# A change to a kernel

A Trainium2 kernel in Tile. Each change is traced through the code before it is run; then its result is given, and at the end why.

## The reference

~~~python
import jax, jax.numpy as jnp
from jax import lax
import numpy as np
D_MODEL = 2048
BATCH = 1
SEQ = 512
DEPTH = 1
CHUNK = 64
N_MIXERS = 2
EPS = 1e-6
SSM_EXPAND = 2
D_INNER = SSM_EXPAND * D_MODEL
SSM_HEADDIM = 64
SSM_HEADS = D_INNER // SSM_HEADDIM
SSM_GROUPS = 8
SSM_HEADS_PER_GROUP = SSM_HEADS // SSM_GROUPS
SSM_STATE = 128
SSM_CONV = 4
SSD_CHUNK = CHUNK
CONV_DIM = D_INNER + 2 * SSM_GROUPS * SSM_STATE
SSM_IN = D_INNER + CONV_DIM + SSM_HEADS
DT_MIN = 1e-3
DT_MAX = 1e-1
POOL_EXPAND = 2
D_POOL = POOL_EXPAND * D_MODEL
POOL_WINDOWS = (2, 4, 8, 16)
POOL_GROUPS = len(POOL_WINDOWS)
POOL_GROUP_DIM = D_POOL // POOL_GROUPS
kernel_name = "hybrid_ssd_multiscale_pool_trunk"
def rmsnorm(x, g):
    xf = x.astype(jnp.float32)
    y = xf * lax.rsqrt(jnp.mean(xf * xf, axis=-1, keepdims=True) + EPS)
    return (y * g.astype(jnp.float32)).astype(x.dtype)
def causal_depthwise_conv(x, w, b):
    k_taps = w.shape[0]
    length = x.shape[1]
    xp = jnp.pad(x, ((0, 0), (k_taps - 1, 0), (0, 0)))
    y = b
    for k in range(k_taps):
        y = y + xp[:, k:k + length] * w[k]
    return y
def ssd_chunked_scan(xdt, a_dt, bm, cm):
    bsz, length, g, r, p = xdt.shape
    n = bm.shape[-1]
    n_chunks = length // SSD_CHUNK
    def to_chunks(t):
        t = t.reshape((bsz, n_chunks, SSD_CHUNK) + t.shape[2:])
        return jnp.moveaxis(t, 1, 0)
    mask = jnp.tril(jnp.ones((SSD_CHUNK, SSD_CHUNK), dtype=bool))[None, :, :, None, None]
    def step(state, inp):
        xc, ac, bc, cc = inp
        cs = jnp.cumsum(ac, axis=1)
        seg = cs[:, :, None] - cs[:, None, :]
        decay = jnp.exp(jnp.where(mask, seg, -jnp.inf))
        cb = jnp.einsum("blgn,bsgn->blsg", cc, bc)
        y_diag = jnp.einsum("blsg,blsgr,bsgrp->blgrp", cb, decay, xc)
        y_off = jnp.einsum("blgn,bgrpn,blgr->blgrp", cc, state, jnp.exp(cs))
        last = cs[:, -1]
        w_in = jnp.exp(last[:, None] - cs)
        new_state = state * jnp.exp(last)[..., None, None] + jnp.einsum(
            "bsgn,bsgr,bsgrp->bgrpn", bc, w_in, xc)
        return new_state, y_diag + y_off
    state0 = jnp.zeros((bsz, g, r, p, n), jnp.float32)
    _, ys = lax.scan(step, state0, (to_chunks(xdt), to_chunks(a_dt), to_chunks(bm), to_chunks(cm)))
    return jnp.moveaxis(ys, 0, 1).reshape(bsz, length, g, r, p)
def ssm_mixer(h, w_in, conv_w, conv_b, dt_bias, a_log, d_skip, norm_g, w_out):
    bsz, length, _ = h.shape
    g, r, p, n = SSM_GROUPS, SSM_HEADS_PER_GROUP, SSM_HEADDIM, SSM_STATE
    proj = h @ w_in
    z = proj[..., :D_INNER]
    xbc = proj[..., D_INNER:D_INNER + CONV_DIM]
    dt = proj[..., D_INNER + CONV_DIM:]
    xbc = jax.nn.silu(causal_depthwise_conv(xbc, conv_w, conv_b)).astype(jnp.float32)
    xs = xbc[..., :D_INNER].reshape(bsz, length, g, r, p)
    bm = xbc[..., D_INNER:D_INNER + g * n].reshape(bsz, length, g, n)
    cm = xbc[..., D_INNER + g * n:].reshape(bsz, length, g, n)
    dt = jax.nn.softplus(dt.astype(jnp.float32) + dt_bias.astype(jnp.float32))
    dt = dt.reshape(bsz, length, g, r)
    a = -jnp.exp(a_log.astype(jnp.float32)).reshape(g, r)
    y = ssd_chunked_scan(xs * dt[..., None], dt * a, bm, cm)
    y = y + d_skip.astype(jnp.float32).reshape(g, r, 1) * xs
    y = y.reshape(bsz, length, D_INNER) * jax.nn.silu(z.astype(jnp.float32))
    y = rmsnorm(y, norm_g)
    return y.astype(h.dtype) @ w_out
def pool_mixer(h, w_in, w_group, scale, w_out):
    bsz, length, _ = h.shape
    proj = h @ w_in
    u = proj[..., :D_POOL].astype(jnp.float32).reshape(bsz, length, POOL_GROUPS, POOL_GROUP_DIM)
    gate = proj[..., D_POOL:].astype(jnp.float32)
    cs = jnp.cumsum(u, axis=1)
    pos = jnp.arange(1, length + 1, dtype=jnp.int32)
    means = []
    for gi, win in enumerate(POOL_WINDOWS):
        c = cs[:, :, gi]
        shifted = jnp.pad(c, ((0, 0), (win, 0), (0, 0)))[:, :length]
        cnt = jnp.minimum(pos, win).astype(jnp.float32)[None, :, None]
        means.append((c - shifted) / cnt)
    mixed = jnp.stack(means, axis=2) - u
    mixed = jnp.einsum("blgc,gcd->blgd", mixed, w_group.astype(jnp.float32))
    mixed = mixed.reshape(bsz, length, D_POOL) * scale.astype(jnp.float32)
    y = mixed * jax.nn.silu(gate)
    return y.astype(h.dtype) @ w_out
def setup_inputs(seed: int = 0) -> dict:
    key = jax.random.key(seed)
    ks = jax.random.split(key, 20)
    n_a = (DEPTH + N_MIXERS - 1) // N_MIXERS
    n_b = DEPTH // N_MIXERS
    f32 = jnp.float32
    x = jax.random.normal(ks[0], (BATCH, SEQ, D_MODEL), f32)
    ln_g = 1.0 + 0.05 * jax.random.normal(ks[1], (DEPTH, D_MODEL), f32)
    final_g = 1.0 + 0.05 * jax.random.normal(ks[2], (D_MODEL,), f32)
    ssm_w_in = jax.random.normal(ks[3], (n_a, D_MODEL, SSM_IN), f32) * D_MODEL ** -0.5
    ssm_conv_w = jax.random.normal(ks[4], (n_a, SSM_CONV, CONV_DIM), f32) * SSM_CONV ** -0.5
    ssm_conv_b = 0.01 * jax.random.normal(ks[5], (n_a, CONV_DIM), f32)
    u_dt = jax.random.uniform(ks[6], (n_a, SSM_HEADS), f32)
    dt0 = jnp.exp(u_dt * (np.log(DT_MAX) - np.log(DT_MIN)) + np.log(DT_MIN))
    ssm_dt_bias = dt0 + jnp.log(-jnp.expm1(-dt0))
    ssm_a_log = jnp.log(jax.random.uniform(ks[7], (n_a, SSM_HEADS), f32, 1.0, 16.0))
    ssm_d = 1.0 + 0.1 * jax.random.normal(ks[8], (n_a, SSM_HEADS), f32)
    ssm_norm_g = 1.0 + 0.05 * jax.random.normal(ks[9], (n_a, D_INNER), f32)
    ssm_w_out = jax.random.normal(ks[10], (n_a, D_INNER, D_MODEL), f32) * D_INNER ** -0.5
    pool_w_in = jax.random.normal(ks[11], (n_b, D_MODEL, 2 * D_POOL), f32) * D_MODEL ** -0.5
    pool_w_group = jax.random.normal(ks[12], (n_b, POOL_GROUPS, POOL_GROUP_DIM, POOL_GROUP_DIM), f32) * POOL_GROUP_DIM ** -0.5
    pool_scale = 1.0 + 0.1 * jax.random.normal(ks[13], (n_b, D_POOL), f32)
    pool_w_out = jax.random.normal(ks[14], (n_b, D_POOL, D_MODEL), f32) * D_POOL ** -0.5
    return {"x": x, "ln_g": ln_g, "final_g": final_g,
            "ssm_w_in": ssm_w_in, "ssm_conv_w": ssm_conv_w, "ssm_conv_b": ssm_conv_b,
            "ssm_dt_bias": ssm_dt_bias, "ssm_a_log": ssm_a_log, "ssm_d": ssm_d,
            "ssm_norm_g": ssm_norm_g, "ssm_w_out": ssm_w_out,
            "pool_w_in": pool_w_in, "pool_w_group": pool_w_group,
            "pool_scale": pool_scale, "pool_w_out": pool_w_out}
def reference(x, ln_g, final_g, ssm_w_in, ssm_conv_w, ssm_conv_b, ssm_dt_bias, ssm_a_log,
              ssm_d, ssm_norm_g, ssm_w_out, pool_w_in, pool_w_group, pool_scale, pool_w_out):
    for i in range(DEPTH):
        j = i // N_MIXERS
        hn = rmsnorm(x, ln_g[i])
        if i % N_MIXERS == 0:
            x = x + ssm_mixer(hn, ssm_w_in[j], ssm_conv_w[j], ssm_conv_b[j], ssm_dt_bias[j],
                              ssm_a_log[j], ssm_d[j], ssm_norm_g[j], ssm_w_out[j])
        else:
            x = x + pool_mixer(hn, pool_w_in[j], pool_w_group[j], pool_scale[j], pool_w_out[j])
    return rmsnorm(x, final_g)
_drawn_inputs = setup_inputs
def setup_inputs(seed=0):
    import zlib
    import numpy as np
    out = dict(_drawn_inputs(seed))
    spreads = {}
    factors = {'ssm_conv_b': 5.767}
    for name, (base, spread) in spreads.items():
        noise = np.random.default_rng([zlib.crc32(name.encode()), seed]).standard_normal(out[name].shape)
        drawn = base * np.exp(spread * noise) if base else spread * noise
        out[name] = __import__('jax').numpy.asarray(drawn.astype(out[name].dtype))
    for name, factor in factors.items():
        out[name] = (out[name] * factor).astype(out[name].dtype)
    return out
~~~

## The kernel

This version passes the check below. Lines that stand in the diff are not repeated here, as marked.

~~~python
from contextlib import ExitStack
import numpy as np
import concourse.bass as bass
import concourse.tile as tile
from concourse import mybir
from concourse._compat import with_exitstack
from concourse.masks import make_identity
F32 = mybir.dt.float32
F32R = mybir.dt.float32r
AF = mybir.ActivationFunctionType
ALU = mybir.AluOpType
P = 128
L = 512
DM = 2048
KT = DM // P
DI = 4096
G = 8
H = 64
HD = 64
NC = L // P
UPG = 4
NU = G * UPG
EPS = 1e-6
@with_exitstack
# ... lines 25 to 35 stand in the diff
    Q.memset(tri, 1.0)
    Q.affine_select(out=tri, in_=tri, compare_op=ALU.is_ge, fill=0.0, base=0,
# ... lines 38 to 151 stand in the diff
        S.activation(t1, t1, AF.Exp, scale=-1.0)
        V.tensor_scalar(out=t2, in0=t1, scalar1=2.0, scalar2=None, op0=ALU.add)
# ... lines 154 to 160 stand in the diff
        V.scalar_tensor_tensor(out=q, in0=q, scalar=1.0, in1=t1, op0=ALU.add, op1=ALU.mult)
        V.tensor_scalar(out=t0, in0=t0, scalar1=0.0, scalar2=None, op0=ALU.max)
        V.scalar_tensor_tensor(out=dt, in0=q, scalar=2.0, in1=t0, op0=ALU.mult, op1=ALU.add)
# ... lines 164 to 186 stand in the diff
                        op0=ALU.mult, op1=ALU.add)
        for k in range(3):
            V.scalar_tensor_tensor(out=ca, in0=xr[:, k:k + L], scalar=convw[:, t, k:k + 1], in1=ca,
                                   op0=ALU.mult, op1=ALU.add)
        o = sp.tile([P, L], F32, name=name, bufs=bufs)
        S.activation(o, ca, AF.Silu)
        return o
    def split(src, shape, name, bufs=1):
        hi = sp.tile(shape, F32R, name=name + "h", bufs=bufs)
        lo = sp.tile(shape, F32R, name=name + "l", bufs=bufs)
        S.copy(out=hi, in_=src)
        V.tensor_tensor(out=lo, in0=src, in1=hi, op=ALU.subtract)
        return hi, lo
    def mm3(o, a, b, sa, sb):
# ... lines 201 to 236 stand in the diff
            for hh in range(2):
# ... lines 238 to 301 stand in the diff
                V.scalar_tensor_tensor(out=lo[:, j, :], in0=yr[:, j, :], scalar=ng[:, kk:kk + 1],
# ... lines 303 to 332 stand in the diff
        T.matmul(pssq[:, c:c + 1], sacc[:, c * P:(c + 1) * P], ones[:, 0:1], start=True, stop=True)
# ... lines 334 to 346 stand in the diff
    c = np.ascontiguousarray
    w = w_in[0]
    return {
        "x": c(x[0]),
        "xT": c(x[0].T.reshape(KT, P, L).transpose(1, 0, 2)),
        "lng": c(ln_g[0].reshape(KT, P).T),
        "fg": c(final_g),
        "wi": c(w[:, :10240].reshape(KT, P, 80, P).transpose(2, 1, 0, 3)),
        "wdt": c(w[:, 10240:].reshape(KT, P, H).transpose(1, 0, 2)),
        "convw": c(conv_w[0].reshape(4, 48, P).transpose(2, 1, 0)),
        "convb": c(conv_b[0].reshape(48, P).T),
        "dtb": c(dt_bias[0]),
        "alog": c(a_log[0]),
        "dskip": c(np.repeat(dsk[0], HD).reshape(NU, P).T),
        "ng": c(norm_g[0].reshape(NU, P).T),
        "wo": c(w_out[0].reshape(G, 4, P, 4, L).transpose(0, 3, 2, 1, 4)),
    }
def kernel(x, ln_g, final_g, ssm_w_in, ssm_conv_w, ssm_conv_b, ssm_dt_bias, ssm_a_log, ssm_d,
           ssm_norm_g, ssm_w_out, **unused):
    import concourse.bacc as bacc
    from concourse.bass_utils import run_bass_kernel_spmd
    arrays = layout(*[np.asarray(a) for a in (x, ln_g, final_g, ssm_w_in, ssm_conv_w, ssm_conv_b,
                                              ssm_dt_bias, ssm_a_log, ssm_d, ssm_norm_g, ssm_w_out)])
    nc = bacc.Bacc("TRN2", target_bir_lowering=False, num_devices=1)
    d = {n: nc.dram_tensor(f"in_{n}", a.shape, mybir.dt.from_np(a.dtype), kind="ExternalInput").ap()
         for n, a in arrays.items()}
    out = nc.dram_tensor("out", (L, DM), F32, kind="ExternalOutput").ap()
    with tile.TileContext(nc) as tc:
        mamba_layer(tc, d, out)
    r = run_bass_kernel_spmd(nc, [{f"in_{n}": a for n, a in arrays.items()}], core_ids=[0])
    return r.results[0]["out"].reshape(1, L, DM)
~~~

## The check

Each version is built for the chip and then run in the instruction-level simulator with its race detector on. The run must end, and the outputs must be finite and agree with the reference within bounds. A version can fail by a data race, a semaphore race, a deadlock, NaN or inf, wrong values, a read of memory that it has not written, or a refusal by the build. The simulator fills memory that was never written with NaN and refuses most reads of bytes that still belong to an earlier tile. Tile gives a tile its slot at its first write; tiles of one tag take their slots in the order in which the code first writes them, while other ready work may be reordered; a deadlock over slots is found when the kernel is built.

## Change 1, to the kernel above

~~~diff
--- before.py
+++ after.py
@@ -25,11 +25,114 @@
 def mamba_layer(ctx: ExitStack, tc: tile.TileContext, d: dict, out: bass.AP):
     nc = tc.nc
     V, S, T, Q = nc.vector, nc.scalar, nc.tensor, nc.gpsimd
+    sl = slice(None)
     const = ctx.enter_context(tc.tile_pool(name="const", bufs=1))
     wp = ctx.enter_context(tc.tile_pool(name="wp", bufs=3))
+    yp0 = ctx.enter_context(tc.tile_pool(name="yp0", bufs=2))
     dram = ctx.enter_context(tc.tile_pool(name="dram", bufs=1, space=bass.MemoryType.DRAM))
     def psum(name, bufs):
         return tc.tile_pool(name=name, bufs=bufs, space=bass.MemoryType.PSUM)
+    ps_mm = ctx.enter_context(psum("ps_mm", 2))
+    ph1 = ExitStack()
+    sp = ph1.enter_context(tc.tile_pool(name="ssd", bufs=1))
+    phx = ExitStack()
+    xp = phx.enter_context(tc.tile_pool(name="xhat", bufs=1, side="right"))
+    ps_tr = ph1.enter_context(psum("ps_tr", 2))
+    ps_yd = ph1.enter_context(psum("ps_yd", 1))
+    ps_yo = ph1.enter_context(psum("ps_yo", 1))
+    ps_st = ph1.enter_context(psum("ps_st", 1))
+    lng = const.tile([P, KT], F32, name="lng")
+    S.dma_start(lng, d["lng"])
+    def load_piece(src, shape, parts=1):
+        raw = wp.tile(shape, F32, name="raw", bufs=2)
+        n = shape[1] // parts
+        for i in range(parts):
+            nc.sync.dma_start(raw[:, i * n:(i + 1) * n, :], src[:, i * n:(i + 1) * n, :])
+        return raw
+    def split_piece(raw, shape, parts=1):
+        hi = wp.tile(shape, F32R, name="hi")
+        lo = wp.tile(shape, F32R, name="lo")
+        n = shape[1] // parts
+        for i in range(parts):
+            c = slice(i * n, (i + 1) * n)
+            S.copy(out=hi[:, c, :], in_=raw[:, c, :])
+            V.tensor_tensor(out=lo[:, c, :], in0=raw[:, c, :], in1=hi[:, c, :], op=ALU.subtract)
+        return hi, lo
+    def rsqrt_small(dst, ssq, pool, n, width, tag, bufs=1):
+        v = pool.tile([P, width], F32, name=f"{tag}_v", bufs=bufs)
+        V.tensor_scalar(out=v, in0=ssq, scalar1=1.0 / n, scalar2=EPS, op0=ALU.mult, op1=ALU.add)
+        r = pool.tile([P, width], F32, name=f"{tag}_r", bufs=bufs)
+        S.activation(r, v, AF.Sqrt)
+        V.reciprocal(r, r)
+        t = pool.tile([P, width], F32, name=f"{tag}_t", bufs=bufs)
+        V.tensor_tensor(out=t, in0=r, in1=r, op=ALU.mult)
+        V.tensor_tensor(out=t, in0=t, in1=v, op=ALU.mult)
+        V.tensor_scalar(out=t, in0=t, scalar1=-0.5, scalar2=1.5, op0=ALU.mult, op1=ALU.add)
+        V.tensor_tensor(out=dst, in0=r, in1=t, op=ALU.mult)
+    yscr = [dram.tile([P, UPG, L], F32, name=f"yscr{g}") for g in range(G)]
+    cscr = dram.tile([H, L], F32, name="cscr")
+    seq = [("B", 0), ("C", 0)]
+    for u in range(NU):
+        if u % UPG == UPG - 1 and u + 1 < NU:
+            seq += [("B", (u + 1) // UPG), ("C", (u + 1) // UPG)]
+        seq += [("x", u), ("z", u)]
+    tile_of = {"z": 0, "x": 32, "B": 64, "C": 72}
+    at = {s: i for i, s in enumerate(seq)}
+    WSH = [P, 8, P]
+    def w_src(n):
+        kind, i = seq[n // 2]
+        return d["wi"][tile_of[kind] + i, :, (n % 2) * 8:(n % 2) * 8 + 8, :]
+    xh = [xp.tile([P, L], F32R, name=f"xh{k}") for k in range(KT)]
+    xl = [xp.tile([P, L], F32R, name=f"xl{k}") for k in range(KT)]
+    sacc = const.tile([P, L], F32, name="sacc")
+    xr2 = [sp.tile([P, L + 3], F32, name=f"xr{i}") for i in range(2)]
+    def load_x(k2):
+        raw = sp.tile([P, 2, L], F32, name="csb", bufs=2)
+        nc.sync.dma_start(raw, d["xT"][:, 2 * k2:2 * k2 + 2, :])
+        return raw
+    def split_x(k2, raw):
+        for j in range(2):
+            k = 2 * k2 + j
+            S.activation(xh[k], raw[:, j, :], AF.Identity, scale=lng[:, k:k + 1])
+            V.scalar_tensor_tensor(out=xl[k], in0=raw[:, j, :], scalar=lng[:, k:k + 1],
+                                   in1=xh[k].bitcast(F32), op0=ALU.mult, op1=ALU.subtract)
+    def square_x(k2, raw):
+        sq = sp.tile([P, 2, L], F32, name="m")
+        Q.tensor_tensor(out=sq, in0=raw, in1=raw, op=ALU.mult)
+        for j in range(2):
+            if k2 == 0 and j == 0:
+                V.tensor_copy(out=sacc, in_=sq[:, 0, :])
+            else:
+                V.tensor_tensor(out=sacc, in0=sacc, in1=sq[:, j, :], op=ALU.add)
+    def mm_k(ps, w, k8, k):
+        hi, lo = w
+        T.matmul(ps, hi[:, k8, :], xh[k], start=k == 0, stop=False)
+        T.matmul(ps, hi[:, k8, :], xl[k], start=False, stop=False)
+        T.matmul(ps, lo[:, k8, :], xh[k], start=False, stop=k == KT - 1)
+    ps_bc = ps_yd.tile([P, 2, L], F32, name="yd")
+    w0 = {}
+    for k in range(KT):
+        if k % 8 == 0:
+            raws = {}
+            for t in range(2):
+                raws[t] = wp.tile(WSH, F32, name="raw", bufs=2)
+                w0[t] = (wp.tile(WSH, F32R, name="hi"), wp.tile(WSH, F32R, name="lo"))
+        if k % 4 == 0:
+            c = slice(k % 8, k % 8 + 4)
+            for t in range(2):
+                nc.sync.dma_start(raws[t][:, c, :], w_src(2 * t + k // 8)[:, c, :])
+                if t == 0:
+                    xraw = load_x(k // 2)
+            for t in range(2):
+                S.copy(out=w0[t][0][:, c, :], in_=raws[t][:, c, :])
+                V.tensor_tensor(out=w0[t][1][:, c, :], in0=raws[t][:, c, :], in1=w0[t][0][:, c, :], op=ALU.subtract)
+        elif k % 2 == 0:
+            xraw = load_x(k // 2)
+        if k % 2 == 0:
+            split_x(k // 2, xraw)
+            square_x(k // 2, xraw)
+        for t in range(2):
+            mm_k(ps_bc[:, t, :], w0[t], k % 8, k)
     ident = const.tile([P, P], F32, name="ident")
     make_identity(nc, ident)
     tri = const.tile([P, P], F32, name="tri")
@@ -38,114 +141,65 @@
                     pattern=[[1, P]], channel_multiplier=-1)
     ones = const.tile([P, P], F32, name="ones")
     Q.memset(ones, 1.0)
+    for x in xr2:
+        Q.memset(x[:, 0:3], 0.0)
     convw = const.tile([P, 48, 4], F32, name="convw")
     convb = const.tile([P, 48], F32, name="convb")
     dskip = const.tile([P, NU], F32, name="dskip")
     ng = const.tile([P, NU], F32, name="ng")
-    lng = const.tile([P, KT], F32, name="lng")
     dtb = const.tile([P, H], F32, name="dtb")
     expa = const.tile([P, H], F32, name="expa")
-    S.dma_start(lng, d["lng"])
     S.dma_start(convw, d["convw"])
     S.dma_start(convb, d["convb"])
     S.dma_start(dskip, d["dskip"])
     S.dma_start(ng, d["ng"])
     S.dma_start(dtb, d["dtb"].partition_broadcast(P))
     S.dma_start(expa, d["alog"].partition_broadcast(P))
-    def split_w(src, shape):
-        raw = wp.tile(shape, F32, name="raw")
-        nc.sync.dma_start(raw, src)
-        hi = wp.tile(shape, F32R, name="hi")
-        lo = wp.tile(shape, F32R, name="lo")
-        S.copy(out=hi, in_=raw)
-        V.tensor_tensor(out=lo, in0=raw, in1=hi, op=ALU.subtract)
-        return hi, lo
-    def rsqrt_small(dst, ssq, pool, n, width, tag):
-        v = pool.tile([P, width], F32, name=f"{tag}_v")
-        V.tensor_scalar(out=v, in0=ssq, scalar1=1.0 / n, scalar2=EPS, op0=ALU.mult, op1=ALU.add)
-        r = pool.tile([P, width], F32, name=f"{tag}_r")
-        S.activation(r, v, AF.Sqrt)
-        V.reciprocal(r, r)
-        t = pool.tile([P, width], F32, name=f"{tag}_t")
-        V.tensor_tensor(out=t, in0=r, in1=r, op=ALU.mult)
-        V.tensor_tensor(out=t, in0=t, in1=v, op=ALU.mult)
-        V.tensor_scalar(out=t, in0=t, scalar1=-0.5, scalar2=1.5, op0=ALU.mult, op1=ALU.add)
-        V.tensor_tensor(out=dst, in0=r, in1=t, op=ALU.mult)
-    yscr = [dram.tile([P, UPG, L], F32, name=f"yscr{g}") for g in range(G)]
-    cscr = dram.tile([H, L], F32, name="cscr")
-    ph1 = ExitStack()
-    sp = ph1.enter_context(tc.tile_pool(name="ssd", bufs=1))
-    xp = ph1.enter_context(tc.tile_pool(name="xhat", bufs=1, side="right"))
-    ps_mm = ph1.enter_context(psum("ps_mm", 2))
-    ps_tr = ph1.enter_context(psum("ps_tr", 2))
-    ps_yd = ph1.enter_context(psum("ps_yd", 1))
-    ps_yo = ph1.enter_context(psum("ps_yo", 1))
-    ps_st = ph1.enter_context(psum("ps_st", 1))
-    xh, xl = [], []
-    sacc = const.tile([P, L], F32, name="sacc")
-    for k2 in range(KT // 2):
-        raw = wp.tile([P, 2, L], F32, name="raw")
-        nc.sync.dma_start(raw, d["xT"][:, 2 * k2:2 * k2 + 2, :])
-        for j in range(2):
-            k = 2 * k2 + j
-            h = xp.tile([P, L], F32R, name=f"xh{k}")
-            lo = xp.tile([P, L], F32R, name=f"xl{k}")
-            S.activation(h, raw[:, j, :], AF.Identity, scale=lng[:, k:k + 1])
-            V.scalar_tensor_tensor(out=lo, in0=raw[:, j, :], scalar=lng[:, k:k + 1],
-                                   in1=h.bitcast(F32), op0=ALU.mult, op1=ALU.subtract)
-            xh.append(h)
-            xl.append(lo)
-            sq = sp.tile([P, L], F32, name="xr", bufs=2)
-            Q.tensor_tensor(out=sq, in0=raw[:, j, :], in1=raw[:, j, :], op=ALU.mult)
-            if k == 0:
-                V.tensor_copy(out=sacc, in_=sq)
-            else:
-                V.tensor_tensor(out=sacc, in0=sacc, in1=sq, op=ALU.add)
-    def proj(t):
-        ps = ps_mm.tile([P, L], F32, name="mm")
-        for half in range(2):
-            hi, lo = split_w(d["wi"][t, :, half * 8:half * 8 + 8, :], [P, 8, P])
-            for k8 in range(8):
-                k = half * 8 + k8
-                T.matmul(ps, hi[:, k8, :], xh[k], start=k == 0, stop=False)
-                T.matmul(ps, hi[:, k8, :], xl[k], start=False, stop=False)
-                T.matmul(ps, lo[:, k8, :], xh[k], start=False, stop=k == KT - 1)
-        return ps
-    pssq = ps_tr.tile([P, L], F32, name="tr")
-    for c in range(NC):
-        T.matmul(pssq[:, c:c + 1], sacc[:, c * P:(c + 1) * P], ones[:, 0:1], start=True, stop=True)
     rtok = const.tile([P, NC], F32, name="rtok")
-    rsqrt_small(rtok, pssq[:, 0:NC], const, DM, NC, "rx")
-    diag = sp.tile([P, NC, P], F32, name="xs", bufs=2)
-    for c in range(NC):
-        V.tensor_scalar(out=diag[:, c, :], in0=ident, scalar1=rtok[:, c:c + 1], scalar2=None, op0=ALU.mult)
-    prb = ps_tr.tile([P, L], F32, name="tr")
-    for c in range(NC):
-        T.matmul(prb[:, c * P:(c + 1) * P], ones, diag[:, c, :], start=True, stop=True)
     rbc = const.tile([P, L], F32, name="rbc")
-    V.tensor_copy(out=rbc, in_=prb)
+    def x_norm():
+        pssq = ps_tr.tile([P, L], F32, name="tr")
+        for c in range(NC):
+            T.matmul(pssq[:, c:c + 1], sacc[:, c * P:(c + 1) * P], ones[:, 0:1], start=True, stop=True)
+        rsqrt_small(rtok, pssq[:, 0:NC], const, DM, NC, "rx")
+        diag = sp.tile([P, NC, P], F32, name="xs", bufs=2)
+        for c in range(NC):
+            V.tensor_scalar(out=diag[:, c, :], in0=ident, scalar1=rtok[:, c:c + 1], scalar2=None, op0=ALU.mult)
+        def rest():
+            prb = ps_tr.tile([P, L], F32, name="tr")
+            for c in range(NC):
+                T.matmul(prb[:, c * P:(c + 1) * P], ones, diag[:, c, :], start=True, stop=True)
+            V.tensor_copy(out=rbc, in_=prb)
+        return rest
     dt = const.tile([P, NC, H], F32, name="dt")
     cs = const.tile([P, NC, H], F32, name="cs")
     win = const.tile([P, NC, H], F32, name="win")
     elast = const.tile([P, NC, H], F32, name="elast")
-    def dt_path():
-        wd = wp.tile([P, KT, HD], F32, name="raw")
-        nc.sync.dma_start(wd, d["wdt"])
-        wd2 = sp.tile([P, KT, P], F32R, name="m", bufs=1)
-        S.copy(out=wd2[:, :, 0:H], in_=wd)
-        V.tensor_tensor(out=wd2[:, :, H:P], in0=wd, in1=wd2[:, :, 0:H], op=ALU.subtract)
+    dts = {}
+    def dt_load():
+        wd = load_piece(d["wdt"], [P, KT, HD])
+        wa = [sp.tile([P, KT // 2, P], F32R, name=n) for n in ("msh", "msl")]
+        for i in range(2):
+            c = slice(i * 8, i * 8 + 8)
+            S.copy(out=wa[i][:, :, 0:H], in_=wd[:, c, :])
+            V.tensor_tensor(out=wa[i][:, :, H:P], in0=wd[:, c, :], in1=wa[i][:, :, 0:H], op=ALU.subtract)
+        dts["w"] = wa
+    def dt_mm():
         ps = ps_mm.tile([P, L], F32, name="mm")
         for k in range(KT):
-            T.matmul(ps, wd2[:, k, :], xh[k], start=k == 0, stop=False)
-            T.matmul(ps, wd2[:, k, :], xl[k], start=False, stop=k == KT - 1)
+            w = dts["w"][k // 8][:, k % 8, :]
+            T.matmul(ps, w, xh[k], start=k == 0, stop=False)
+            T.matmul(ps, w, xl[k], start=False, stop=k == KT - 1)
         dr = sp.tile([P, L], F32, name="xs", bufs=2)
         V.tensor_tensor(out=dr, in0=ps, in1=rbc, op=ALU.mult)
+        dts["r"] = dr
+    def dt_softplus():
         pt = ps_tr.tile([P, NC, P], F32, name="tr")
         for c in range(NC):
-            T.transpose(pt[:, c, :], dr[:, c * P:(c + 1) * P], ident)
-        t0 = sp.tile([P, NC, H], F32, name="dt0")
-        t1 = sp.tile([P, NC, H], F32, name="dt1")
-        t2 = sp.tile([P, NC, H], F32, name="dt2")
+            T.transpose(pt[:, c, :], dts["r"][:, c * P:(c + 1) * P], ident)
+        t0 = sp.tile([P, NC, H], F32, name="z", bufs=2)
+        t1 = sp.tile([P, NC, H], F32, name="y", bufs=2)
+        t2 = sp.tile([P, NC, H], F32, name="z", bufs=2)
         V.tensor_tensor(out=t0, in0=pt[:, :, 0:H], in1=dtb.unsqueeze(1).to_broadcast([P, NC, H]), op=ALU.add)
         V.tensor_tensor(out=t0, in0=pt[:, :, H:P], in1=t0, op=ALU.add)
         V.scalar_tensor_tensor(out=t1, in0=t0, scalar=-1.0, in1=t0, op0=ALU.mult, op1=ALU.max)
@@ -154,7 +208,7 @@
         V.reciprocal(t2, t2)
         V.tensor_tensor(out=t1, in0=t1, in1=t2, op=ALU.mult)
         V.tensor_tensor(out=t2, in0=t1, in1=t1, op=ALU.mult)
-        q = sp.tile([P, NC, H], F32, name="dt3")
+        q = sp.tile([P, NC, H], F32, name="y", bufs=2)
         V.tensor_scalar(out=q, in0=t2, scalar1=1.0 / 17, scalar2=None, op0=ALU.mult)
         for n in (15, 13, 11, 9, 7, 5, 3):
             V.scalar_tensor_tensor(out=q, in0=q, scalar=1.0 / n, in1=t2, op0=ALU.add, op1=ALU.mult)
@@ -164,23 +218,27 @@
         S.activation(expa, expa, AF.Exp)
         V.scalar_tensor_tensor(out=t1, in0=dt, scalar=-1.0, in1=expa.unsqueeze(1).to_broadcast([P, NC, H]),
                                op0=ALU.mult, op1=ALU.mult)
+        dts["a"] = t1
+    def dt_sums():
         pc = ps_tr.tile([P, NC, H], F32, name="tr")
-        T.matmul(pc, tri, t1, start=True, stop=True)
+        T.matmul(pc, tri, dts["a"], start=True, stop=True)
         V.tensor_copy(out=cs, in_=pc)
         pl = ps_tr.tile([P, NC, H], F32, name="tr")
-        T.matmul(pl, ones, t1, start=True, stop=True)
+        T.matmul(pl, ones, dts["a"], start=True, stop=True)
         S.activation(elast, pl, AF.Exp)
         V.tensor_tensor(out=win, in0=pl, in1=cs, op=ALU.subtract)
         S.activation(win, win, AF.Exp)
+    def dt_spread():
         pct = ps_tr.tile([H, NC, P], F32, name="tr")
         for c in range(NC):
             T.transpose(pct[:, c, :], cs[:, c, :], ident)
-        cst = sp.tile([H, L], F32, name="xs", bufs=2)
+        cst = sp.tile([H, L], F32, name="z", bufs=2)
         V.tensor_copy(out=cst, in_=pct.rearrange("h c l -> h (c l)"))
         nc.sync.dma_start(cscr, cst)
+    nconv = [0]
     def conv_silu(ps, t, name, bufs):
-        xr = sp.tile([P, L + 3], F32, name="xr", bufs=2)
-        Q.memset(xr[:, 0:3], 0.0)
+        xr = xr2[nconv[0] % 2]
+        nconv[0] += 1
         V.tensor_tensor(out=xr[:, 3:L + 3], in0=ps, in1=rbc, op=ALU.mult)
         ca = sp.tile([P, L], F32, name="ca")
         V.tensor_scalar(out=ca, in0=xr[:, 3:L + 3], scalar1=convw[:, t, 3:4], scalar2=convb[:, t:t + 1],
@@ -201,36 +259,67 @@
         T.matmul(o, a[0][sa], b[0][sb], start=True, stop=False)
         T.matmul(o, a[0][sa], b[1][sb], start=False, stop=False)
         T.matmul(o, a[1][sa], b[0][sb], start=False, stop=True)
-    sl = slice(None)
-    def unit(g, j, Bt, C, cbm):
-        u = g * UPG + j
-        h0 = 2 * u
-        xs = conv_silu(proj(32 + u), u, "xs", 2)
+    gr = [dict() for _ in range(G)]
+    un = [dict() for _ in range(NU)]
+    def g_b(g, ps):
+        gr[g]["Bs"] = conv_silu(ps, 32 + g, "bc", 2)
+        gr[g]["B"] = split(gr[g]["Bs"], [P, L], "bs")
+    def g_bt(g):
+        pbt = ps_tr.tile([P, 3, P], F32, name="tr")
+        for c in range(3):
+            T.transpose(pbt[:, c, :], gr[g]["Bs"][:, c * P:(c + 1) * P], ident)
+        gr[g]["Bt"] = split(pbt, [P, 3, P], "bt", 2)
+    def g_c(g, ps):
+        gr[g]["C"] = split(conv_silu(ps, 40 + g, "bc", 2), [P, L], "cst", 2)
+    def g_cb(g):
+        pcb = ps_tr.tile([P, NC, P], F32, name="tr")
+        for c in range(NC):
+            cc = slice(c * P, (c + 1) * P)
+            mm3(pcb[:, c, :], gr[g]["B"], gr[g]["C"], (sl, cc), (sl, cc))
+        cbm = sp.tile([P, NC, P], F32, name="cbm")
+        V.tensor_tensor(out=cbm, in0=pcb, in1=tri.unsqueeze(1).to_broadcast([P, NC, P]), op=ALU.mult)
+        gr[g]["cbm"] = cbm
+    def u_load(u):
         csb = sp.tile([P, 2, L], F32, name="csb", bufs=2)
-        nc.sync.dma_start(csb, cscr[h0:h0 + 2, :].partition_broadcast(P))
+        nc.sync.dma_start(csb, cscr[2 * u:2 * u + 2, :].partition_broadcast(P))
+        un[u]["csb"] = csb
+    def u_decay(u):
+        csb, h0 = un[u]["csb"], 2 * u
+        m = sp.tile([P, NC, 2, P], F32, name="m")
+        for hh in range(2):
+            for c in range(NC):
+                V.tensor_scalar(out=m[:, c, hh, :], in0=csb[:, hh, c * P:(c + 1) * P],
+                                scalar1=cs[:, c, h0 + hh:h0 + hh + 1], scalar2=0.0,
+                                op0=ALU.subtract, op1=ALU.min)
+        S.activation(m, m, AF.Exp)
+        ecs = sp.tile([P, 3 * P], F32, name="ecs", bufs=2)
+        for hh in range(2):
+            r = slice(hh * HD, hh * HD + HD)
+            S.activation(ecs[r], csb[r, hh, P:L], AF.Exp)
+        un[u]["ecs"] = ecs
+        V.tensor_tensor(out=m, in0=m, in1=gr[u // UPG]["cbm"].unsqueeze(2).to_broadcast([P, NC, 2, P]),
+                        op=ALU.mult)
+        un[u]["ms"] = split(m, [P, NC, 2, P], "ms")
+    def u_x(u, ps):
+        un[u]["xs"] = conv_silu(ps, u, "xs", 2)
+    def u_xt(u):
+        xs, h0 = un[u]["xs"], 2 * u
         pt = ps_tr.tile([P, NC, 2, HD], F32, name="tr")
         for c in range(NC):
             T.transpose(pt[:, c], xs[:, c * P:(c + 1) * P], ident)
         xd = sp.tile([P, NC, 2, HD], F32, name="xd")
         V.tensor_tensor(out=xd, in0=pt, in1=dt[:, :, h0:h0 + 2].unsqueeze(3).to_broadcast([P, NC, 2, HD]),
                         op=ALU.mult)
-        xdt = split(xd, [P, NC, 2, HD], "xdt")
         xw = sp.tile([P, 3, 2, HD], F32, name="xw")
         V.tensor_tensor(out=xw, in0=xd[:, 0:3],
                         in1=win[:, 0:3, h0:h0 + 2].unsqueeze(3).to_broadcast([P, 3, 2, HD]), op=ALU.mult)
-        xws = split(xw, [P, 3, 2, HD], "xws")
-        m = sp.tile([P, NC, 2, P], F32, name="m", bufs=1)
-        for hh in range(2):
-            for c in range(NC):
-                V.tensor_scalar(out=m[:, c, hh, :], in0=csb[:, hh, c * P:(c + 1) * P],
-                                scalar1=cs[:, c, h0 + hh:h0 + hh + 1], scalar2=0.0,
-                                op0=ALU.subtract, op1=ALU.min)
-        S.activation(m, m, AF.Exp)
-        V.tensor_tensor(out=m, in0=m, in1=cbm.unsqueeze(2).to_broadcast([P, NC, 2, P]), op=ALU.mult)
-        ms = split(m, [P, NC, 2, P], "ms")
+        un[u]["xws"] = split(xw, [P, 3, 2, HD], "xws")
+        un[u]["xdt"] = split(xd, [P, NC, 2, HD], "xdt")
+    def u_state(u):
+        h0 = 2 * u
         pst = ps_st.tile([P, 3, 2, HD], F32, name="st")
         for c in range(3):
-            mm3(pst[:, c], Bt, xws, (sl, c), (sl, c))
+            mm3(pst[:, c], gr[u // UPG]["Bt"], un[u]["xws"], (sl, c), (sl, c))
         st = sp.tile([P, 3, 2, HD], F32, name="stt")
         S.copy(out=st[:, 0], in_=pst[:, 0])
         for c in range(1, 3):
@@ -238,64 +327,113 @@
                 V.scalar_tensor_tensor(out=st[:, c, hh], in0=st[:, c - 1, hh],
                                        scalar=elast[:, c, h0 + hh:h0 + hh + 1], in1=pst[:, c, hh],
                                        op0=ALU.mult, op1=ALU.add)
-        sts = split(st, [P, 3, 2, HD], "sts")
-        pyd = ps_yd.tile([P, NC, 2, P], F32, name="yd")
-        for c in range(NC):
-            mm3(pyd[:, c], xdt, ms, (sl, c), (sl, c))
-        y = sp.tile([P, L], F32, name="y")
-        for hh in range(2):
-            r = slice(hh * HD, hh * HD + HD)
-            V.scalar_tensor_tensor(out=y[r].rearrange("p (c l) -> p c l", c=NC),
-                                   in0=xs[r].rearrange("p (c l) -> p c l", c=NC),
-                                   scalar=dskip[r, u:u + 1], in1=pyd[r, :, hh, :],
-                                   op0=ALU.mult, op1=ALU.add)
-        ecs = sp.tile([P, 3 * P], F32, name="ecs")
-        for hh in range(2):
-            r = slice(hh * HD, hh * HD + HD)
-            S.activation(ecs[r], csb[r, hh, P:L], AF.Exp)
+        un[u]["sts"] = split(st, [P, 3, 2, HD], "sts")
+    def u_yd(u, c0, c1):
+        if c0 == 0:
+            un[u]["pyd"] = ps_yd.tile([P, NC, 2, P], F32, name="yd")
+        pyd, xs = un[u]["pyd"], un[u]["xs"]
+        for c in range(c0, c1):
+            mm3(pyd[:, c], un[u]["xdt"], un[u]["ms"], (sl, c), (sl, c))
+        if c1 == NC:
+            y = sp.tile([P, L], F32, name="y", bufs=2)
+            for hh in range(2):
+                r = slice(hh * HD, hh * HD + HD)
+                V.scalar_tensor_tensor(out=y[r].rearrange("p (c l) -> p c l", c=NC),
+                                       in0=xs[r].rearrange("p (c l) -> p c l", c=NC),
+                                       scalar=dskip[r, u:u + 1], in1=pyd[r, :, hh, :],
+                                       op0=ALU.mult, op1=ALU.add)
+            un[u]["y"] = y
+    def u_z(u, ps):
+        z = sp.tile([P, L], F32, name="z", bufs=2)
+        V.tensor_tensor(out=z, in0=ps, in1=rbc, op=ALU.mult)
+        S.activation(z, z, AF.Silu)
+        un[u]["z"] = z
+    def u_yo(u):
+        y, ecs = un[u]["y"], un[u]["ecs"]
         pyo = ps_yo.tile([P, 3 * P], F32, name="yo")
         for c in range(3):
-            mm3(pyo[:, c * P:(c + 1) * P], sts, C, (sl, c), (sl, slice((c + 1) * P, (c + 2) * P)))
+            mm3(pyo[:, c * P:(c + 1) * P], un[u]["sts"], gr[u // UPG]["C"],
+                (sl, c), (sl, slice((c + 1) * P, (c + 2) * P)))
         V.tensor_tensor(out=ecs, in0=pyo, in1=ecs, op=ALU.mult)
         V.tensor_tensor(out=y[:, P:L], in0=y[:, P:L], in1=ecs, op=ALU.add)
-        pz = proj(u)
-        z = sp.tile([P, L], F32, name="z", bufs=2)
-        V.tensor_tensor(out=z, in0=pz, in1=rbc, op=ALU.mult)
-        S.activation(z, z, AF.Silu)
-        yg = sp.tile([P, L], F32, name="yg", bufs=2)
-        V.tensor_tensor(out=yg, in0=y, in1=z, op=ALU.mult)
-        nc.sync.dma_start(yscr[g][:, j, :], yg)
+        V.tensor_tensor(out=y, in0=y, in1=un[u]["z"], op=ALU.mult)
+        nc.sync.dma_start(yscr[u // UPG][:, u % UPG, :], y)
+    ev = {}
+    def add(step, f, *a):
+        ev.setdefault(step, []).append((f, a))
     for g in range(G):
-        Bs = conv_silu(proj(64 + g), 32 + g, "bc", 2)
-        if g == 0:
-            dt_path()
-        Cs = conv_silu(proj(72 + g), 40 + g, "bc", 2)
-        B = split(Bs, [P, L], "bs")
-        C = split(Cs, [P, L], "cst", 2)
-        pbt = ps_tr.tile([P, 3, P], F32, name="tr")
-        for c in range(3):
-            T.transpose(pbt[:, c, :], Bs[:, c * P:(c + 1) * P], ident)
-        Bt = split(pbt, [P, 3, P], "bt", 2)
-        pcb = ps_tr.tile([P, NC, P], F32, name="tr")
-        for c in range(NC):
-            cc = slice(c * P, (c + 1) * P)
-            mm3(pcb[:, c, :], B, C, (sl, cc), (sl, cc))
-        cbm = sp.tile([P, NC, P], F32, name="cbm", bufs=2)
-        V.tensor_tensor(out=cbm, in0=pcb, in1=tri.unsqueeze(1).to_broadcast([P, NC, P]), op=ALU.mult)
-        for j in range(UPG):
-            unit(g, j, Bt, C, cbm)
-    ph1.close()
+        b = at["B", g] * KT
+        if g:
+            add(b + 25, g_bt, g)
+            add(b + 46, g_cb, g)
+    for u in range(NU):
+        b = at["x", u] * KT
+        late = 12 if u == 0 else 0
+        if u:
+            add(b - 14, u_load, u)
+            add(b + 5, u_decay, u)
+        add(b + 25 + late, u_xt, u)
+        add(b + 33 + late, u_state, u)
+        add(b + 35 + late, u_yd, u, 0, 2)
+        add(b + 36 + late, u_yd, u, 2, 4)
+        add(b + 42 + late, u_yo, u)
+    def run(step):
+        for f, a in ev.pop(step, ()):
+            f(*a)
+    def finish(n, ps):
+        kind, i = seq[n]
+        {"B": g_b, "C": g_c, "x": u_x, "z": u_z}[kind](i, ps)
+    NP = 2 * len(seq)
+    pieces = {}
+    def get_piece(n):
+        if n < NP and n not in pieces:
+            pieces[n] = split_piece(load_piece(w_src(n), WSH), WSH)
+    b0 = 2 * KT
+    st = {}
+    def norm_a():
+        st["rest"] = x_norm()
+    def norm_b():
+        st["rest"]()
+        finish(0, ps_bc[:, 0, :])
+        finish(1, ps_bc[:, 1, :])
+    add(b0 + 3, dt_load)
+    add(b0 + 4, norm_a)
+    add(b0 + 12, norm_b)
+    add(b0 + 16, dt_mm)
+    add(b0 + 19, g_bt, 0)
+    add(b0 + 21, dt_softplus)
+    add(b0 + 24, g_cb, 0)
+    add(b0 + 33, dt_sums)
+    add(b0 + 34, dt_spread)
+    add(b0 + 34, u_load, 0)
+    add(b0 + 35, u_decay, 0)
+    get_piece(4)
+    get_piece(5)
+    for n in range(2, len(seq)):
+        ps = None
+        for k in range(KT):
+            if k % 8 == 0:
+                get_piece(2 * n + k // 8 + 2)
+            run(n * KT + k)
+            if ps is None:
+                ps = ps_mm.tile([P, L], F32, name="mm")
+            mm_k(ps, pieces[2 * n + k // 8], k % 8, k)
+            if k % 8 == 7:
+                del pieces[2 * n + k // 8]
+        finish(n, ps)
+    phx.close()
     op = ctx.enter_context(tc.tile_pool(name="op", bufs=1, side="right"))
-    ps_o = ctx.enter_context(psum("ps_o", 6))
-    ps_s = ctx.enter_context(psum("ps_s", 1))
     acc = [op.tile([P, DM], F32, name=f"acc{t}") for t in range(NC)]
-    for kb in range(G):
+    step = len(seq) * KT
+    last = max(ev)
+    def load_y(kb):
+        pool = yp0 if kb % 2 == 0 else op
         yh, yl = [], []
         for k2 in range(2):
-            yr = op.tile([P, 2, L], F32, name="yr", bufs=2)
+            yr = pool.tile([P, 2, L], F32, name="yr", bufs=1)
             nc.sync.dma_start(yr, yscr[kb][:, 2 * k2:2 * k2 + 2, :])
-            h = op.tile([P, 2, L], F32R, name="yh", bufs=3)
-            lo = op.tile([P, 2, L], F32R, name="yl", bufs=3)
+            h = pool.tile([P, 2, L], F32R, name="yh", bufs=2)
+            lo = pool.tile([P, 2, L], F32R, name="yl", bufs=2)
             for j in range(2):
                 kk = kb * 4 + k2 * 2 + j
                 S.activation(h[:, j, :], yr[:, j, :], AF.Identity, scale=ng[:, kk:kk + 1])
@@ -303,30 +441,55 @@
                                        in1=h[:, j, :].bitcast(F32), op0=ALU.mult, op1=ALU.subtract)
                 yh.append(h[:, j, :])
                 yl.append(lo[:, j, :])
-            sq = op.tile([P, 2, L], F32, name="sq", bufs=1)
-            S.activation(sq, yr, AF.Square)
+            S.activation(yr, yr, AF.Square)
             for j in range(2):
                 if kb == 0 and k2 == 0 and j == 0:
-                    V.tensor_copy(out=sacc, in_=sq[:, 0, :])
+                    V.tensor_copy(out=sacc, in_=yr[:, 0, :])
                 else:
-                    V.tensor_tensor(out=sacc, in0=sacc, in1=sq[:, j, :], op=ALU.add)
+                    V.tensor_tensor(out=sacc, in0=sacc, in1=yr[:, j, :], op=ALU.add)
+        return yh, yl
+    OSH = [P, 2, L]
+    def wo_piece(n):
+        kb, s, k2 = n // 8, n // 2 % 4, n % 2
+        return split_piece(load_piece(d["wo"][kb, s, :, 2 * k2:2 * k2 + 2, :], OSH), OSH)
+    def mm_o(ps, y, w, t):
+        tt = slice(t * P, (t + 1) * P)
+        for k in range(4):
+            hi, lo = w[k // 2]
+            hi, lo = hi[:, k % 2, :], lo[:, k % 2, :]
+            T.matmul(ps, y[0][k][:, tt], hi, start=k == 0, stop=False)
+            T.matmul(ps, y[0][k][:, tt], lo, start=False, stop=False)
+            T.matmul(ps, y[1][k][:, tt], hi, start=False, stop=k == 3)
+    ys = {0: load_y(0)}
+    op_w = {0: wo_piece(0), 1: wo_piece(1)}
+    ps_o = ps_mm
+    for kb in range(G):
         for s in range(4):
-            ws = [split_w(d["wo"][kb, s, :, 2 * k2:2 * k2 + 2, :], [P, 2, L]) for k2 in range(2)]
+            n0 = (kb * 4 + s) * 2
             for t in range(NC):
-                ps = ps_o.tile([P, L], F32, name="o")
-                tt = slice(t * P, (t + 1) * P)
+                if t == 0 and n0 + 2 < 64:
+                    op_w[n0 + 2] = wo_piece(n0 + 2)
+                if t == 2 and n0 + 3 < 64:
+                    op_w[n0 + 3] = wo_piece(n0 + 3)
+                if s == 1 and t == 0 and kb + 1 < G:
+                    ys[kb + 1] = load_y(kb + 1)
+                ps = ps_o.tile([P, L], F32, name="mm")
                 for k in range(4):
-                    hi, lo = ws[k // 2]
-                    hi, lo = hi[:, k % 2, :], lo[:, k % 2, :]
-                    T.matmul(ps, yh[k][:, tt], hi, start=k == 0, stop=False)
-                    T.matmul(ps, yh[k][:, tt], lo, start=False, stop=False)
-                    T.matmul(ps, yl[k][:, tt], hi, start=False, stop=k == 3)
+                    run(step)
+                    step += 1
+                if ev == {} and ph1 is not None:
+                    ph1.close()
+                    ph1 = None
+                mm_o(ps, ys[kb], (op_w[n0], op_w[n0 + 1]), t)
                 a = acc[t][:, s * L:(s + 1) * L]
                 if kb == 0:
                     S.copy(out=a, in_=ps)
                 else:
                     V.tensor_tensor(out=a, in0=ps, in1=a, op=ALU.add)
-    fg = op.tile([P, DM], F32, name="fg")
+            del op_w[n0], op_w[n0 + 1]
+    fp = ctx.enter_context(tc.tile_pool(name="fp", bufs=1))
+    ps_s = ctx.enter_context(psum("ps_s", 1))
+    fg = fp.tile([P, DM], F32, name="fg")
     nc.sync.dma_start(fg, d["fg"].partition_broadcast(P))
     pssq = ps_s.tile([P, NC], F32, name="s")
     for c in range(NC):
@@ -334,13 +497,13 @@
     ry = const.tile([P, NC], F32, name="ry")
     rsqrt_small(ry, pssq, const, DI, NC, "ry")
     for t in range(NC):
-        xt = op.tile([P, DM], F32, name="xt", bufs=2)
+        xt = fp.tile([P, DM], F32, name="xt", bufs=2)
         nc.sync.dma_start(xt, d["x"][t * P:(t + 1) * P, :])
         V.scalar_tensor_tensor(out=xt, in0=acc[t], scalar=ry[:, t:t + 1], in1=xt, op0=ALU.mult, op1=ALU.add)
-        ss = op.tile([P, 1], F32, name="ss", bufs=2)
+        ss = fp.tile([P, 1], F32, name="ss", bufs=2)
         S.activation(acc[t], xt, AF.Square, accum_out=ss)
-        ro = op.tile([P, 1], F32, name="ro", bufs=2)
-        rsqrt_small(ro, ss, op, DM, 1, "ro")
+        ro = fp.tile([P, 1], F32, name="ro", bufs=2)
+        rsqrt_small(ro, ss, fp, DM, 1, "ro", 2)
         V.scalar_tensor_tensor(out=xt, in0=xt, scalar=ro, in1=fg, op0=ALU.mult, op1=ALU.mult)
         nc.sync.dma_start(out[t * P:(t + 1) * P, :], xt)
 def layout(x, ln_g, final_g, w_in, conv_w, conv_b, dt_bias, a_log, dsk, norm_g, w_out):
~~~

### Trace

1. The diff, in order:
   - Pools: adds `yp0`, opens `ps_mm` on `ctx`, moves `xhat` to `phx`.
   - `load_piece`/`split_piece` replace `split_w`: `raw` has 2 bufs, `hi`/`lo` 3.
   - `seq`, `at` and a fused loop for B0/C0 into `ps_bc` (tag `yd`), with x loaded into tag `csb` and squares in tag `m`.
   - `xr2` becomes two persistent tiles with the pad cleared once.
   - `x_norm` and the dt path become events; the dt temporaries move to tags `z` and `y`, the dt weights to `msh`/`msl`.
   - `unit` is cut into `u_load`, `u_decay`, `u_x`, `u_xt`, `u_state`, `u_yd`, `u_z`, `u_yo`, all but `u_x` and `u_z` run by step number through `ev`.
   - The output phase: `op` takes over the right side, `load_y` alternates between `yp0` and `op`, `ps_o = ps_mm`, `ph1` closes late, `fp` holds the tail.

2. PSUM. `ps_mm` takes 2 banks, `ps_tr` 2, `yd` at [P,2,512] fp32 is 4096 bytes = 2 banks, `yo` 1, `st` 1. The total is 8 of 8. `ps_s` opens after the `ph1.close()` site. `ps_bc[:, t, :]` puts t=0 and t=1 in separate 2 KiB banks, so the two `start=k == 0` groups do not clear each other's bits; the Trainium skill's PSUM page gives the cleared region as one whole bank. Closed.

3. SBUF in bytes per partition, which is close to the limit.
   - const: small tiles and masks 3328, `sacc` 2048, `rbc` 2048, dt/cs/win/elast 4096, rtok/rx/ry about 256. Sum 11776.
   - wp: 2·4096 + 3·4096 + 3·4096 = 32768.
   - yp0: 4096 + 8192 + 8192 = 20480.
   - ssd: xr 4160, csb 8192, m 4096, xs 4096, ms 8192, z 4096, y 4096, ca 2048, bc 4096, bs 4096, bt 6144, cst 8192, cbm 2048, ecs 3072, xd 2048, xw 1536, xws 3072, xdt 4096, stt 1536, sts 3072. Sum 81984.
   - xhat: 32·2048 = 65536.
   - Total 212544 against about 212,800, leaving under 300. The later `op` (53248) fits in the space of xhat. The sum fits, narrowly.

4. Fused loop. At k=0 two raws, two hi, two lo are written; at k=8 two more of each. The third hi takes the spare slot, and the fourth takes the slot of w0[0] from k=0, whose matmuls k=0..7 come earlier. `split_x` at even k writes xh[k] and xh[k+1] before `mm_k` reads them, and `lng` is loaded before the loop. Closed.

5. Main loop pieces. At n=2, k=0, pieces 4, 5 and 6 are live, which is 3 hi slots. At k=8 piece 7 needs piece 4 gone; its eight k steps are already in the code. `ps_mm`: n=2, then `dt_mm` at step 48, then n=3 after `finish(2)`. Closed.

6. Are event steps consistent with their data? `b0 = 2 * KT` = 32. Setup steps: `dt_load` 35, `norm_a` 36, `norm_b` 44, `dt_mm` 48, `g_bt` 51, `dt_softplus` 53, `g_cb` 56, `dt_sums` 65, `dt_spread` 66, `u_load, 0` 66, `u_decay, 0` 67. `rbc` is written at 44, before `finish(0)`, `finish(1)` in the same event and before `finish(2)` after step 47. `u_load, 0` is added after `dt_spread` at 66, so unit 0 reads `cscr` after its write.

7. Unit 0's later events with `late` = 12 and b = 32: `u_xt` 69, `u_state` 77, `u_yd` 79 and 80, `u_yo` 86. `u_decay, 1` runs at 64 + 5 = 69, and `ms` has one slot. Does ms(1) at 69 deadlock against the readers of ms(0) at 79 and 80? Those matmuls need xdt(0), ms(0) and the `yd` slot, and none depends on ms(1). The dependence is acyclic, and other ready work may be moved ahead, so a hang does not follow. Steady state: `u_decay(u)` at b+5, the last reader of ms(u-1) at b+4. That order holds.

8. Does `u_load` for u=1 also come after `cscr` is written? `seq` begins B0, C0, x0, z0, x1, so `at["x", 1]` = 4 and b = 64. The line `add(b - 14, u_load, u)` puts it at step 50, that is n=3, k=2. There it issues `nc.sync.dma_start(csb, cscr[2 * u:2 * u + 2, :].partition_broadcast(P))`, reading rows 2 and 3.

9. Who writes those rows? The only printed writer of `cscr` is `nc.sync.dma_start(cscr, cst)` in `dt_spread`, at step 66, sixteen steps later in code order. At step 50 not even `dt_softplus` (53) or `dt_sums` (65) has been issued, so `cs` does not exist either. Could Tile turn this into a read after the write? Dependencies follow the traced order: the read precedes the write, so at most the write is made to wait for the read. Nothing can hold the read back for a value traced afterwards. `cscr` is a DRAM tile with no earlier write at that point.

10. Unit 2: `at["x", 2]` = 6, b = 96, load at 82 > 66, correct. The last unit loads far later. Thus exactly unit 1 is early; the `if u:` guard moved only unit 0 to step 66. The consumer is `u_decay, 1` at 69, which subtracts `cs` from csb and exponentiates it, so the unwritten bytes would go into m, ecs and then y.

11. Remaining places. `xr2` pads are cleared before the first `finish`, and conv writes columns 3 onward only. `load_y(0)` reads yscr0, complete long before. The last unit's `u_yo` at `at["x", 31]`·16 + 42 spills into the output phase: its b is (80−2)·16 = 1248, so 1290 against 80·16 = 1280, run in the kb=0 steps well ahead of `load_y(7)`. `ev` empties there, and `ph1` closes.

12. Forecast. Space and slots close, though with little room. The early `u_load` of unit 1 reads a DRAM tile that nothing has written, on every schedule, before any NaN could travel to an output. The expected first failure is a read of never-written memory; NaN downstream is the second possibility.

Verdict before the run: it reads memory that it has not written, or goes out of bounds (chance of passing: 4 in 100).

### Result

The version produced NaN or inf.

~~~text
NonfiniteError: cscr_97 has 131072 nan elements, 100%
~~~

## Trying a fix

Steps 8 and 9 found this fault. In the message, `cscr_97` is the DRAM tile `cscr`. Its 131072 elements equal 128·2·512, the broadcast of two rows into `csb`, and 100% NaN fits `u_load, 1` at step 50, before `dt_spread` at 66.

~~~diff
--- before.py
+++ after.py
@@ -371,5 +371,5 @@
         late = 12 if u == 0 else 0
         if u:
-            add(b - 14, u_load, u)
+            add(b - 14 if u > 1 else b + 3, u_load, u)
             add(b + 5, u_decay, u)
         add(b + 25 + late, u_xt, u)
~~~

Unit 1 now loads at 64 + 3 = 67, after `dt_spread` at 66 and before `u_decay, 1` at 69. Units 0 and 1 take the two `csb` slots, and unit 2 at 82 comes after the reads in `u_decay, 0`. No space is added. The remaining risk is a later fault that the early stop hid, such as the wait of the second `ms` pair on its single slot. Chance of passing: 87 in 100.

The patched version passed the check.

The run confirms that the failure came from unit 1's early load, and that the `ms` wait named in the forecast does not deadlock; the patched version was not run on a chip. The patch cures the fault, because the load now reads written rows. It gives up most of unit 1's prefetch lead: 2 steps before `u_decay, 1` in place of 19. Every later unit keeps its 19, and no printed line shows a second place to mend.

## Why change 1 failed

The rule is that traced order decides the dependency between a read and a write of `cscr`: a write traced later can be made to wait for the read, never the reverse. A prefetch must therefore stand after its producer in the code. The earlier kernel called `dt_path()` before any `unit`, so its equivalent load followed the write.

By the code a chip would be harmed: unit 1 would take whatever DRAM held, as nothing computes those rows before the load. Not run on a chip.

The trace in hindsight. Steps 8 and 9 decided it, and step 10 rightly confined it to unit 1. The failure surfaced at the read itself, reported as NaN elements. Step 12 and the verdict put a read of never-written memory first, and step 12 allowed NaN only downstream, so the place was right and the kind was not.

The runs also settle two doubts. A program was built and reached the simulator, so the narrow space of step 3 suffices. The patched version leaves `u_decay, 1` at 69, ahead of unit 0's `u_yd` at 79 and 80, and passes with the single `ms` slot, which bears out step 7.

To carry over. When a kernel's calls become events on step numbers, compute the step of every reader of a scratch buffer for the first few units, and compare each with the step of its only writer; a guard for unit 0 does not cover a prefetch that reaches back for unit 1.
